# Transformer layer with dilated attention, convolution, routed experts and gated embedding

A Trainium2 kernel in raw Bass, and a series of changes to it. Each change is traced through the code, then its result is given.

The kernel is raw engine code: sync, Pool, Activation, Vector and Tensor blocks each run their own instruction stream, ordered by named semaphores. Phases follow one another over 1024 prompt rows and 32 sample rows cut into nine tiles: input projection, convolution, prompt attention, sample attention, output projection with router, expert blocks and a final gate. `over_tiles` steps each engine through the tiles with two-slot buffers indexed by `a.u`, and four SBUF regions are reused across phases through `view`. PSUM is four pairs of banks: in prompt attention, scores use `bank[0]` and `bank[1]`, transposed probabilities `bk[4]` and `bk[5]`, and outputs `bk[6]` and `bk[7]`. Sixteen head and block turns per head pair follow the shared list `ORDER` on the Tensor, Vector and Activation engines.

## The inputs

The reference program's inputs, by name, type and shape:

~~~text
x_prompt: float32 [1, 1024, 1024]
x_sample: float32 [8, 4, 1024]
cache_k: float32 [1, 8, 2048, 8, 64]
cache_v: float32 [1, 8, 2048, 8, 64]
state_conv: float32 [1, 8, 2, 512]
p_prompt: float32 [1, 1, 1024, 256]
p_sample: float32 [1, 8, 4, 256]
rel_bias: float32 [32, 8]
g_mix: float32 [1, 1024]
w_in: float32 [1, 1024, 3072]
q_gain: float32 [1, 64]
k_gain: float32 [1, 64]
conv_w: float32 [1, 3, 512]
g_out_att: float32 [1, 512]
g_out_conv: float32 [1, 512]
w_out: float32 [1, 1024, 1024]
g_ffn: float32 [1, 1024]
w_router_group: float32 [1, 1024, 4]
w_router_expert: float32 [1, 1024, 32]
w_gate: float32 [1, 32, 1024, 256]
w_up: float32 [1, 32, 1024, 256]
w_down: float32 [1, 32, 256, 1024]
g_ple: float32 [1, 1024]
w_ple_gate: float32 [1, 1024, 1024]
w_ple_proj: float32 [1, 256, 1024]
~~~

## The kernel

This version passes the check below. Parts that the changes do not touch are left out, as marked.

~~~python
import math
from contextlib import ExitStack
import numpy as np
import concourse.bass as bass
from concourse import mybir
F32 = mybir.dt.float32
I32 = mybir.dt.int32
BF16 = mybir.dt.bfloat16
ALU = mybir.AluOpType
ACT = mybir.ActivationFunctionType
AX = mybir.AxisListType
P = 128
D = 1024
SEQ = 1024
NB, NT = 8, 4
SAMP = NB * NT
PT = SEQ // P
TILES = PT + 1
TOK = SEQ + SAMP
H, DH = 8, 64
AD = H * DH
CD = D - AD
MIX = 3 * AD + 3 * CD
PAST = 2048
DC = D // P
CC = CD // P
NG = 4
PATTERNS = ((128, 1), (512, 4), (2048, 16))
NBUCKET, MAXD = 32, 2048
GROUPS, EPG = 4, 8
NE = GROUPS * EPG
FE = 256
PLE = 256
EPS = 1e-6
NEG = -1e30
NEAR, FAR = 512, 96
SK = NEAR + NT * FAR
SKN = SK + SAMP
CAP = 128
NOV = 16
NBLK = NE + NOV
NTH = -(-TOK // CAP)
ZLEN = 1152
RG = GROUPS + NE
def bucket(dist):
    dist = np.maximum(dist, 0)
    half = NBUCKET // 2
    large = half + (np.log(np.maximum(dist, 1) / half) / math.log(MAXD / half) * (NBUCKET - half)).astype(np.int64)
    return np.where(dist < half, dist, np.minimum(large, NBUCKET - 1))
def log_count(dist):
    n = sum(((dist >= 0) & (dist <= w) & (dist % d == 0)).astype(np.int64) for w, d in PATTERNS)
    return np.where(n > 0, np.log(np.maximum(n, 1)), NEG).astype(np.float32)
def constants():
# ... lines 54 to 59 left out
    c["c_log_p"] = np.tile(log_count(dist)[None, :], (H, 1))
# ... lines 61 to 90 left out
    c["c_blk"] = np.tile(np.arange(NOV, dtype=np.float32)[None, :], (P, 1))
    return c
class Tile:
    def __init__(self, t, u, k, rows=P):
        self.t, self.u, self.k, self.rows = t, u, k, rows
        self.first = isinstance(t, int) and t == 0
        self.early = isinstance(t, int) and t < 2
T = TILES
USES = ((TILES + 1) // 2, TILES // 2)
ORDER = [u for i in range(PT // 2) for u in ((0, PT - 1 - i), (1, i), (1, PT - 1 - i), (0, i))]
def tp_uses(n):
    return sum(-(-(i + 1) // 4) for _, i in ORDER[:n])
def fixed(t):
    return Tile(t, t % 2, t // 2, P if t < PT else SAMP)
def over_tiles(eng, step):
    step(None, fixed(0), fixed(1))
    with eng.Fori(0, 3) as i:
        step(Tile(2 * i, 0, i), Tile(2 * i + 1, 1, i), Tile(2 * i + 2, 0, i + 1))
        step(Tile(2 * i + 1, 1, i), Tile(2 * i + 2, 0, i + 1), Tile(2 * i + 3, 1, i + 1))
    step(fixed(6), fixed(7), fixed(8))
    step(fixed(7), fixed(8), None)
def waits_end(eng, seen):
    eng.sem_inc(seen, 1)
def rows_of(prompt, sample, a):
    return sample if a.rows == SAMP else prompt[bass.ds(a.t * P, P), :]
def build(nc, I, O):
    ctx = ExitStack()
    with ctx, nc.allow_non_contiguous_dma(reason="gains and router weights, a few KB"):
        _build(nc, I, O, ctx)
def _build(nc, I, O, ctx):
    sem_cache = {}
    def S(name):
        if name not in sem_cache:
            sem_cache[name] = ctx.enter_context(nc.semaphore(name))
        return sem_cache[name]
    def sb(name, n, dt=F32):
        return ctx.enter_context(nc.sbuf_tensor(name, [P, n], dt))
    brev = nc.dram_tensor("brev_dram", [H, ZLEN], F32).ap()
    m_dram = nc.dram_tensor("m_dram", [TOK, D], F32).ap()
    y_dram = nc.dram_tensor("y_dram", [2 * TOK, D], F32).ap()
    list_dram = nc.dram_tensor("list_dram", [CAP * NBLK, 2], I32).ap()
    def view(region, at, *dims):
        n = int(np.prod(dims))
        v = region[:, at:at + n]
        if len(dims) == 2:
            v = v.rearrange("p (a b) -> p a b", a=dims[0])
        if len(dims) == 3:
            v = v.rearrange("p (a b c) -> p a b c", a=dims[0], b=dims[1])
        return v
# ... lines 140 to 162 left out
    QT = view(R2, 0, NG, SEQ)
    KT = view(R2, 4096, NG, SEQ)
    V = view(R2, 8192, TILES, H, DH + 1)
    yT = view(R3, 0, CC, TOK)
    x_in = [view(R3, 1024 * s, D) for s in range(2)]
    qk_sq = view(R3, 2048, D)
    junk = R3[:, 3072:3072 + 512].bitcast(BF16)
    bp = R4[0:H, 0:ZLEN]
    logp = R4[0:H, 1152:1152 + ZLEN]
    hotp = R4[0:NBUCKET, 2304:2304 + ZLEN]
    hots = R4[:, 3456:3456 + SK + 2 * SAMP]
    relp = R4[0:NBUCKET, 4416:4424]
    relbd = R4[:, 4424:4424 + P]
    st_in = R4[0:16, 4552:4552 + CD]
# ... lines 177 to 185 left out
    KV = [view(R1, 4096 * s, 2, 4, AD) for s in range(3)] + [view(R1, 15872, 2, 4, AD)]
    ktc = view(R1, 12288, NG, SK)
    Z = [view(R1, 15872 + 1024 * s, SEQ) for s in range(4)]
# ... lines 189 to 191 left out
    Eb = [view(R4, 1024 * s, SEQ) for s in range(2)]
    PTb = [view(R4, 2048 + 1024 * s, PT, P) for s in range(2)]
    Es = view(R4, 0, SKN)
    PTs = view(R4, 2048, 9, P)
    qbd = R4[:, 4096:4096 + 512].rearrange("p (b g t h) -> p b g t h", b=4, g=NG, t=NT)
    masked = view(R4, 4608, AD)
    mask = view(R4, 5120, AD)
    sel = view(R4, 5632, 2, SAMP)
    sel_st = view(R4, 5696, SAMP)
    w_out = view(R1, 0, 2 * CC, D)
    gffn = view(R1, 8192, D)
    gple = view(R2, 9216, D)
    w_rt = view(R1, 10240, DC, RG)
    x_re = [view(R1, 10528 + 1024 * s, D) for s in range(2)]
    m_st = [view(R1, 12576 + 1024 * s, D) for s in range(2)]
# ... lines 207 to 213 left out
    def scratch(*dims):
        at = scratch_at[0]
        scratch_at[0] += int(np.prod(dims))
        assert scratch_at[0] <= 26624
        return view(R1, at, *dims)
# ... lines 219 to 233 left out
    SLOTS = [R4[:, 0:6144]] + [R1[:, 6144 * s:6144 * (s + 1)] for s in range(3)]
# ... lines 235 to 266 left out
    bank = [ctx.enter_context(nc.psum_tensor(f"pair{i}", [P, 1024], F32)) for i in range(4)]
# ... lines 268 to 277 left out
    NCONST = 15
    @block.sync
    def _(sp):
        def const(dst, src):
            sp.dma_start(dst, src).then_inc(S("const_in"), 16)
        const(ident[:, :], I["c_ident"])
        const(gmix[:, :], I["g_mix"][0].rearrange("(p c) -> p c", c=DC))
        def load_x(a):
            if not a.early:
                sp.wait_ge(S("xT_full"), 2 * a.t - 2)
            sp.dma_start(x_in[a.u][0:a.rows, :], rows_of(xp, xs, a)).then_inc(S(f"in{a.u}"), 16)
# ... lines 289 to 303 left out
        sp.dma_start(blk[:, :], I["c_blk"]).then_inc(S("code_in"), 16)
        sp.wait_ge(S("relbd_zero"), 1)
        for t in range(NT):
            sp.dma_start(relbd[NBUCKET * t:NBUCKET * (t + 1), :].rearrange("p (b t h) -> p b t h", b=4, t=NT)[:, :, t, :],
                         I["rel_bias"].unsqueeze(1).broadcast_to([NBUCKET, 4, H])).then_inc(S("relbd_in"), 16)
        sp.dma_start(gqk[:, DH:2 * DH], I["k_gain"][0:1, :].broadcast_to([P, DH])).then_inc(S("relbd_in"), 16)
        for c in range(DC):
            sp.dma_start(wA[:, c, :], w_in_r[:, c, 0:3 * AD]).then_inc(S("wA_in"), 16)
        over_tiles(sp, lambda prev, cur, nxt: load_x(nxt) if nxt is not None else None)
        for q in range(CC):
            if q >= 2:
                sp.wait_ge(S("cB_full"), 3 * (q - 1))
            sp.dma_start(wB[q % 2], w_conv_r[:, :, 3:6, q, :]).then_inc(S(f"wB_in{q % 2}"), 16)
        sp.wait_ge(S("prj_full"), 3 * TILES)
        sp.wait_ge(S("brev_out"), 16)
        def load_z(hd, s):
            sp.dma_start(Z[s], bass.AP(brev.tensor, ZLEN * hd, [[1, P], [1, SEQ]])).then_inc(S(f"att_in{s}"), 16)
        for s in range(4):
            load_z(s, s)
        for pair in range(2):
            sp.wait_ge(S("scored"), 16 * (pair + 1))
            for s in (2 * pair, 2 * pair + 1):
                load_z(4 + s, s)
# ... lines 327 to 331 left out
        for g in range(2):
            for kind in range(2):
                for bb in range(4):
# ... lines 335 to 346 left out
                    sp.dma_start(KV[bb][0:FAR, 1, :, :].rearrange("p a d -> p (a d)"),
                                 src[0:16 * FAR, :].rearrange("(p a) d -> p (a d)", a=16)[:, 0:NT * AD]).then_inc(S(f"att_in{bb}"), 16)
        sp.wait_ge(S("sample_done"), 2)
        sp.wait_ge(S("v_out"), 16 * TILES)
# ... lines 351 to 356 left out
        def load_x2(a):
            if not a.early:
                sp.wait_ge(S("h_done"), 2 * a.t - 2)
            sp.dma_start(x_re[a.u][0:a.rows, :], rows_of(xp, xs, a)).then_inc(S(f"in{a.u}"), 16)
        def load_expert(e, s):
            sp.dma_start(SLOTS[s][:, 0:2048], wg_r[e]).then_inc(S(f"w_in{s}"), 16)
            sp.dma_start(SLOTS[s][:, 2048:4096], wu_r[e]).then_inc(S(f"w_in{s}"), 16)
            sp.dma_start(SLOTS[s][:, 4096:6144], wd_r[e]).then_inc(S(f"w_in{s}"), 16)
# ... lines 365 to 408 left out
    def _(pool):
# ... lines 410 to 418 left out
        def xt_copy(a):
            pool.wait_ge(S("xT_done"), 2 * a.t + 2)
            pool.tensor_copy(xT[:, :, bass.ds(a.t * P, a.rows)], xTs[a.u][:, :, 0:a.rows]).then_inc(S("xT_kept"), 1)
        def store_kv(a):
# ... lines 423 to 426 left out
            pool.wait_ge(S("prj_free"), 3 * a.t + 3)
            pool.dma_start(vd.rearrange("r (h d) -> r h d", h=H), V[0:a.rows, a.t, :, 0:DH]).then_inc(S("v_out"), 16)
        def step(prev, cur, nxt):
            if nxt is not None:
                xt_copy(nxt)
            store_kv(cur)
# ... lines 433 to 443 left out
        def copies(a):
            if not a.early:
                pool.wait_ge(S("oC_full"), 2 * a.t - 2)
                pool.wait_ge(S("ss"), a.t + T - 1)
            pool.tensor_copy(at_st[a.u][0:a.rows, :], att[0:a.rows, a.t, :]).then_inc(S("at_copied"), 1)
            pool.tensor_tensor(y_st[a.u][:, :, 0:a.rows], yT[:, :, bass.ds(a.t * P, a.rows)],
                               gconv[:, :].unsqueeze(2).broadcast_to([P, CC, a.rows]), ALU.mult).then_inc(S("y_copied"), 1)
        def store_m(a):
            pool.wait_ge(S("m_done"), a.t + 1)
            pool.dma_start(m_dram[SEQ:TOK, :] if a.rows == SAMP else m_dram[bass.ds(a.t * P, P), :],
                           m_st[a.u][0:a.rows, :]).then_inc(S(f"out{a.u}"), 16)
        pool.wait_ge(S("sample_done"), 2)
        def step_e(prev, cur, nxt):
            if nxt is not None:
                copies(nxt)
            store_m(cur)
        copies(fixed(0))
        over_tiles(pool, step_e)
        pool.wait_ge(S("code_in"), 32)
        pool.wait_ge(S("list_blank"), 16)
        for k in range(2):
            pool.wait_ge(S("pos_done"), k + 1)
            for t in range(TILES):
                n = P if t < PT else SAMP
                pool.indirect_dma_start(out=list_dram, out_offset=bass.IndirectOffsetOnAxis(ap=pos_i[0:n, TILES * k + t:TILES * k + t + 1], axis=0),
                                        in_=code[0:n, 4 * t + 2 * k:4 * t + 2 * k + 2], in_offset=None,
                                        bounds_check=CAP * NBLK - 1, oob_is_err=False).then_inc(S("list_out"), 16)
        pool.memset(xg[0], 0.0).then_inc(S("xg_zero"), 1)
        pool.memset(xg[1], 0.0).then_inc(S("xg_zero"), 1)
        pool.wait_ge(S("list_out"), 16 * 2 * TILES)
        pool.dma_start(lists[0:CAP, :], list_dram.rearrange("(s b) c -> s (b c)", b=NBLK)).then_inc(S("lists_in"), 16)
        pool.wait_ge(S("lists_in"), 16)
        pool.wait_ge(S("out0"), 32 * USES[0])
        pool.wait_ge(S("out1"), 32 * USES[1])
        pool.wait_ge(S("xg_zero"), 2)
        def gather(n, u):
            if not (isinstance(n, int) and n < 2):
                pool.wait_ge(S("rowsT_full"), 2 * n - 2)
            pool.tensor_copy(idx_c[0:CAP, u:u + 1], lists[0:CAP, bass.ds(2 * n, 1)]).then_inc(S("src_idx"), 1)
            pool.wait_ge(S("src_idx"), n + 1)
            waits_end(pool, S("pool_seen"))
            pool.indirect_dma_start(out=xg[u], out_offset=None, in_=m_dram,
                                    in_offset=bass.IndirectOffsetOnAxis(ap=idx_c[0:CAP, u:u + 1], axis=0),
                                    bounds_check=TOK - 1, oob_is_err=False).then_inc(S(f"rows_in{u}"), 16)
        def scatter(n, u, k):
            if not (isinstance(n, int) and n < 2):
                pool.wait_ge(S(f"rows_out{u}"), 16 * k)
            pool.tensor_copy(idx_c[0:CAP, 2 + u:3 + u], lists[0:CAP, bass.ds(2 * n + 1, 1)]).then_inc(S("dst_idx"), 1)
            pool.wait_ge(S("dst_idx"), n + 1)
            pool.wait_ge(S("rows_done"), 2 * n + 2)
            waits_end(pool, S("pool_seen"))
            pool.indirect_dma_start(out=y_dram, out_offset=bass.IndirectOffsetOnAxis(ap=idx_c[0:CAP, 2 + u:3 + u], axis=0),
                                    in_=yo[u], in_offset=None,
                                    bounds_check=2 * TOK - 1, oob_is_err=False).then_inc(S(f"rows_out{u}"), 16)
        def exchange(first, count):
            for n in range(4):
                gather(first + n, n % 2)
# ... lines 501 to 516 left out
        def store(a):
            pool.wait_ge(S("out_done"), a.t + 1)
            pool.dma_start(rows_of(O[0], O[1], a), ot[a.u][0:a.rows, :]).then_inc(S(f"out{a.u}"), 16)
# ... lines 520 to 525 left out
    def _(act):
        def root(out, ss, n):
            return act.activation(out, ss, ACT.Sqrt, bias=eps[0:ss.shape[0], :], scale=1.0 / n)
# ... lines 529 to 537 left out
        def scale_x(a):
            act.wait_ge(S("rs_done"), a.t + 1)
            act.activation(x_in[a.u][0:a.rows, :], x_in[a.u][0:a.rows, :], ACT.Copy,
                           scale=rs_x[0:a.rows, a.u:a.u + 1]).then_inc(S("xn"), 1)
# ... lines 542 to 570 left out
        scale_x(fixed(0))
        def step(prev, cur, nxt):
            if nxt is not None:
                square_x(nxt)
                scale_x(nxt)
            evac_qkv(cur)
            if prev is not None:
                evac_qkT(prev)
# ... lines 579 to 595 left out
        with act.Fori(0, 2) as it:
            for pp in range(2):
                def exp(n):
                    hh, i = ORDER[n]
                    act.wait_ge(S("scored"), 32 * it + 16 * pp + n + 1)
                    w = P * (i + 1)
                    act.activation(Eb[n % 2][:, 0:w], Eb[n % 2][:, 0:w], ACT.Exp, bias=nmax[:, n % 2:n % 2 + 1],
                                   scale=-1.0).then_inc(S("exp_done"), 1)
                t_use = [0]
                def evac_pt(n):
                    hh, i = ORDER[n]
                    act.wait_ge(S("o_full"), 32 * it + 16 * pp + (n - 1 if n >= 2 else 0))
                    for j0 in range(0, i + 1, 4):
                        m = min(4, i + 1 - j0)
                        act.wait_ge(S("tp_full"), 48 * it + 24 * pp + t_use[0] + 1)
                        act.activation(PTb[n % 2][:, j0:j0 + m, :],
                                       bk[4 + t_use[0] % 2].rearrange("p (a b) -> p a b", b=P)[:, 0:m, ::-1],
                                       ACT.Copy).then_inc(S("tp_free"), 1)
                        t_use[0] += 1
# ... lines 615 to 635 left out
        def square_att(a):
# ... lines 637 to 641 left out
            act.wait_ge(S("ss"), a.t + T + 1)
            root(msa[0:a.rows, a.u:a.u + 1], ssa[0:a.rows, a.u:a.u + 1], AD).then_inc(S("ms"), 1)
        def square_h(a):
            act.wait_ge(S("h_done"), 2 * a.t + 2)
            act.activation(junkE[0:a.rows, :], h[0:a.rows, a.t, :], ACT.Square,
                           accum_out=ssh[0:a.rows, a.u:a.u + 1]).then_inc(S("ssh"), 1)
            act.wait_ge(S("ssh"), a.t + 1)
            root(msh[0:a.rows, a.u:a.u + 1], ssh[0:a.rows, a.u:a.u + 1], D).then_inc(S("mean"), 1)
# ... lines 650 to 655 left out
        def step_e(prev, cur, nxt):
            if nxt is not None:
                square_att(nxt)
            if prev is not None:
                evac_mT(prev)
            square_h(cur)
# ... lines 662 to 710 left out
        def step_h(prev, cur, nxt):
            if nxt is not None:
                square_f(nxt)
            gate(cur)
            if nxt is not None:
                evac_hnT(nxt)
# ... lines 717 to 720 left out
    def _(dve):
# ... lines 722 to 733 left out
        dve.wait_ge(S("relbd_in"), 16 * 5)
        dve.tensor_scalar(gqk[:, 0:DH], gqk[:, 0:DH], DH ** -0.5, None, ALU.mult).then_inc(S("gq_done"), 1)
        def rstd(a):
            n, u = a.rows, a.u
            dve.wait_ge(S("ms"), a.t + 1)
            dve.reciprocal(rs_x[0:n, u:u + 1], ms_x[0:n, u:u + 1]).then_inc(S("rs_done"), 1)
        def evac_xT(a):
            n = a.rows
            if not a.early:
                dve.wait_ge(S("prj_full"), 3 * a.t - 3)
                dve.wait_ge(S("xT_kept"), a.t - 1)
            for j in range(2):
                dve.wait_ge(S("xT_full"), 2 * a.t + j + 1)
                ins = dve.tensor_tensor(xTs[a.u][:, 4 * j:4 * j + 4, 0:n],
                                        bk[j].rearrange("p (g n) -> p g n", g=4)[:, :, 0:n],
                                        gmix[:, 4 * j:4 * j + 4].unsqueeze(2).broadcast_to([P, 4, n]), ALU.mult)
                ins.then_inc(S("xT_done"), 1)
        def qk_norm(a):
            n, u = a.rows, a.u
            dve.wait_ge(S("qk_sq"), a.t + 1)
            dve.tensor_reduce(hd_s[0:n, :], qk_sq[0:n, :].rearrange("p (h d) -> p h d", d=DH), AX.X, ALU.add).then_inc(S("hd_sum"), 1)
            dve.wait_ge(S("mean"), a.t + 1)
            dve.reciprocal(hd_q[0:n, :], hd_r[0:n, :]).then_inc(S("rstd"), 1)
            dve.wait_ge(S("rstd"), a.t + 1)
            v = qk[u][0:n, :].rearrange("p (h d) -> p h d", d=DH)
            dve.tensor_tensor(v, v, hd_q[0:n, :].unsqueeze(2).broadcast_to([n, 2 * H, DH]), ALU.mult).then_inc(S("scaled"), 1)
            dve.wait_ge(S("scaled"), a.t + 1)
            w = qk[u][0:n, :].rearrange("p (s h d) -> p s h d", s=2, d=DH)
            dve.tensor_tensor(w, w, gqk[0:n, :].rearrange("p (s d) -> p s d", s=2).unsqueeze(2).broadcast_to([n, 2, H, DH]),
                              ALU.mult).then_inc(S("qk_norm"), 1)
        def step(prev, cur, nxt):
            if nxt is not None:
                rstd(nxt)
                evac_xT(nxt)
            qk_norm(cur)
        dve.wait_ge(S("brev_out"), 16)
        dve.wait_ge(S("gq_done"), 1)
        rstd(fixed(0))
        evac_xT(fixed(0))
        over_tiles(dve, step)
        wj = convw[:, :].rearrange("p (j c) -> p j c", j=3)
        ysv = yT[:, :, SEQ:TOK]
# ... lines 776 to 823 left out
        dve.wait_ge(S("ssc"), 1)
        dve.tensor_copy(ssc[:, 0:PT], bk[7][:, 0:PT]).then_inc(S("ssc"), 1)
        dve.tensor_copy(ssc[0:SAMP, PT:TILES], bk[7][0:SAMP, PT:TILES]).then_inc(S("ssc"), 1)
        dve.wait_ge(S("ssc"), 4)
        dve.reciprocal(rc, rc).then_inc(S("ssc"), 1)
        dve.wait_ge(S("qkT_done"), TILES)
        with dve.Fori(0, 2) as it:
            for pp in range(2):
                base = 32 * it + 16 * pp
                dve.tensor_copy(qst[pp], QT[:, 2 * it + pp, :]).then_inc(S("qst"), 1)
                dve.tensor_copy(kst[pp], KT[:, 2 * it + pp, :]).then_inc(S("qst"), 1)
                def bias(n):
                    hh, i = ORDER[n]
                    w = P * (i + 1)
                    if n < 2:
                        dve.wait_ge(S(f"att_in{2 * pp + hh}"), 16 * (it + 1))
                    dve.wait_ge(S("s_full"), base + n + 1)
                    dve.wait_ge(S("tp_full"), 24 * (2 * it + pp) + (tp_uses(n - 1) if n >= 2 else 0))
                    waits_end(dve, S("dve_seen"))
                    dve.tensor_tensor_reduce(Eb[n % 2][:, 0:w], bank[n % 2][:, 0:w], Z[2 * pp + hh][:, SEQ - w:SEQ], -1.0, 3e38,
                                             ALU.add, ALU.min, nmax[:, n % 2:n % 2 + 1]).then_inc(S("scored"), 1)
                def evac_o(n):
                    hh, i = ORDER[n]
                    dve.wait_ge(S("o_full"), base + n + 1)
                    dve.reciprocal(rden[:, n:n + 1], bk[6 + n % 2][:, DH:DH + 1]).then_inc(S("rden"), 1)
                    dve.wait_ge(S("rden"), base + n + 1)
                    dve.tensor_scalar(att[:, i, bass.ds((4 * it + 2 * pp + hh) * DH, DH)], bk[6 + n % 2][:, 0:DH],
                                      rden[:, n:n + 1], None, ALU.mult).then_inc(S("o_free"), 1)
                bias(0)
                bias(1)
                for n in range(16):
                    if n + 2 < 16:
                        bias(n + 2)
                    if n >= 1:
                        evac_o(n - 1)
                evac_o(15)
        dve.wait_ge(S("o_full"), 64)
        dve.memset(qbd, 0.0).then_inc(S("qbd_zero"), 1)
        dve.memset(att[0:SAMP, PT, :], 0.0).then_inc(S("qbd_zero"), 1)
        dve.wait_ge(S("qbd_zero"), 2)
        dve.wait_ge(S("const_in"), 16 * (NCONST + 2))
        with dve.Fori(0, 2) as g:
            dve.wait_ge(S("ss_done"), 4 * g)
            for hd in range(H):
                gg, lo = hd // 2, 64 * (hd % 2)
                dve.tensor_copy(qbd[lo:lo + 64, :, gg, :, hd],
                                qts[lo:lo + 64, gg, bass.ds(16 * g, 16)].rearrange("p (b t) -> p b t", t=NT)).then_inc(S("qbd"), 1)
            dve.tensor_copy(sel_st, sel[:, g, :]).then_inc(S("qbd"), 1)
            dve.tensor_copy(bias_s[:, SK:SKN], bias_new[:, bass.ds(SAMP * g, SAMP)]).then_inc(S("qbd"), 1)
            for bb in range(4):
                for gg in range(NG):
# ... lines 875 to 882 left out
            dve.wait_ge(S("ss_exp"), g + 1)
            dve.reciprocal(rdens, dens).then_inc(S("rdens"), 1)
            dve.wait_ge(S("rdens"), g + 1)
            dve.wait_ge(S("so_full"), 4 * g + 4)
            dve.scalar_tensor_tensor(masked, bk[6], rdens, mask, ALU.mult, ALU.mult).then_inc(S("masked"), 1)
            dve.wait_ge(S("sum_full"), g + 1)
            dve.tensor_tensor(att[0:SAMP, PT, :], bk[7][0:SAMP, :], att[0:SAMP, PT, :], ALU.add).then_inc(S("sample_done"), 1)
            dve.wait_ge(S("sample_done"), g + 1)
        def ra_of(a):
            n, u = a.rows, a.u
            dve.wait_ge(S("ms"), a.t + T + 1)
            dve.reciprocal(ra[0:n, u:u + 1], msa[0:n, u:u + 1]).then_inc(S("ra_done"), 1)
        def evac_atT(a):
            n = a.rows
            dve.wait_ge(S("atT_full"), a.t + 1)
            dve.tensor_tensor(atT[a.u][:, :, 0:n], bk[4].rearrange("p (g n) -> p g n", g=CC)[:, :, 0:n],
                              gatt[:, :].unsqueeze(2).broadcast_to([P, CC, n]), ALU.mult).then_inc(S("atT_done"), 1)
# ... lines 900 to 924 left out
        def take_logits(a):
            n = a.rows
            dve.wait_ge(S("lg_full"), a.t + 1)
            dve.tensor_copy(lg[0:n, a.t, :], bk[7][0:n, 0:RG]).then_inc(S("logits_done"), 1)
        def step_e(prev, cur, nxt):
            if nxt is not None:
                ra_of(nxt)
                evac_atT(nxt)
            residual(cur)
            make_m(cur)
            if prev is not None:
                take_logits(prev)
# ... lines 937 to 947 left out
        def then(ins):
            seq[0] += 1
            ins.then_inc(S("r_step"), 1)
            dve.wait_ge(S("r_step"), seq[0])
        G2, EE = GROUPS, NE
        iota = misc[:, 0:NE]
        def bc(ap, n):
            return ap.unsqueeze(2).broadcast_to([P, ap.shape[1], n])
# ... lines 956 to 1039 left out
        def hidden(n, u):
            dve.wait_ge(S("silu"), n + 1)
            gbank = bk[2 + u][:, 0:4 * CAP].rearrange("p (s j n) -> p s j n", s=2, j=2)
            dve.tensor_tensor(hT[u], gbank[:, 1], sg[u], ALU.mult).then_inc(S("hidden"), 1)
# ... lines 1044 to 1073 left out
        def finish(a):
# ... lines 1075 to 1083 left out
            dve.tensor_tensor(ot[u][0:n, :], ot[u][0:n, :], h2[u][0:n, :], ALU.add).then_inc(S("out_done"), 1)
        def step_h(prev, cur, nxt):
            if nxt is not None:
                combine(nxt)
            finish(cur)
# ... lines 1089 to 1092 left out
    def _(pe):
# ... lines 1094 to 1096 left out
        for j in range(3):
            mm(bk[4 + j][0:H, 0:384], relp, hotp[:, 384 * j:384 * j + 384], start=True, stop=True).then_inc(S("bias_full"), 1)
        mm(bk[2], relbd, hots[:, 0:512], start=True, stop=True).then_inc(S("bias_full"), 1)
        mm(bk[3][:, 0:SK + 2 * SAMP - 512], relbd, hots[:, 512:SK + 2 * SAMP], start=True, stop=True).then_inc(S("bias_full"), 1)
        for q in range(CC):
            last = pe.transpose(bk[7][:, 16 * q:16 * q + 16], st_in[:, P * q:P * q + P], ident[0:16, 0:16])
        last.then_inc(S("bias_full"), 1)
        def trans_x(a):
            n = a.rows
            pe.wait_ge(S("xn"), a.t + 1)
            if not a.first:
                pe.wait_ge(S("xT_done"), 2 * a.t)
            for j in range(2):
                for c in range(4 * j, 4 * j + 4):
                    last = pe.transpose(bk[j][:, P * (c % 4):P * (c % 4) + n], x_in[a.u][0:n, c:D:DC], ident[0:n, 0:n])
                last.then_inc(S("xT_full"), 1)
        def project(a, part):
            n = a.rows
            if part == 0:
                pe.wait_ge(S("xT_done"), 2 * a.t + 2)
            for s in (part,):
                if not a.first:
                    pe.wait_ge(S("prj_free"), 3 * a.t + s - 2)
                for c in range(DC):
                    if a.first and s == 0:
                        pe.wait_ge(S("wA_in"), 16 * DC)
                    last = mm(bk[4 + s][0:n, :], xTs[a.u][:, c, 0:n], wA[:, c, AD * s:AD * s + AD],
                              start=(c == 0), stop=(c == DC - 1))
                last.then_inc(S("prj_full"), 1)
        def trans_qk(a):
            n = a.rows
            pe.wait_ge(S("qk_norm"), a.t + 1)
            if not a.first:
                pe.wait_ge(S("qkT_free"), a.t)
            for g in range(NG):
                last = pe.transpose(bk[2][:, P * g:P * g + n], qk[a.u][0:n, P * g:P * g + P], ident[0:n, 0:n])
            last.then_inc(S("qkT_full"), 1)
            if not a.first:
                pe.wait_ge(S("qkT_done"), a.t)
            for g in range(NG):
                last = pe.transpose(bk[3][:, P * g:P * g + n], qk[a.u][0:n, AD + P * g:AD + P * g + P], ident[0:n, 0:n])
            last.then_inc(S("qkT_full"), 1)
        pe.wait_ge(S("bias_done"), 7)
        trans_x(fixed(0))
        def step(prev, cur, nxt):
            project(cur, 0)
            project(cur, 1)
            if nxt is not None:
                trans_x(nxt)
            project(cur, 2)
            if prev is not None:
                trans_qk(prev)
        over_tiles(pe, step)
        trans_qk(fixed(8))
        pe.wait_ge(S("ones_set"), 3)
        pe.wait_ge(S("xT_kept"), TILES)
        pe.wait_ge(S("xT_done"), 2 * TILES)
        pe.wait_ge(S("qkT_done"), TILES)
        pe.wait_ge(S("prj_free"), 3 * TILES)
# ... lines 1156 to 1177 left out
            last = mm(bk[7][0:n, t:t + 1], y_sum[:, P * t:P * t + n], ones[:, 0:1], start=True, stop=True)
        last.then_inc(S("ssc_full"), 1)
        pe.wait_ge(S("new_done"), 1)
        pe.wait_ge(S("ssc"), 3)
        pe.wait_ge(S("u_done"), 3 * CC)
        pe.wait_ge(S("y_done"), 3 * CC)
        with pe.Fori(0, 2) as it:
            for pp in range(2):
                base = 32 * it + 16 * pp
                t_use = [0]
                def score(n):
                    hh, i = ORDER[n]
                    lo, w = 64 * hh, P * (i + 1)
                    if n == 0:
                        pe.wait_ge(S("qst"), 4 * it + 2 * pp + 2)
                    pe.wait_ge(S("scored"), base + (n - 1 if n >= 2 else 0))
                    for c0 in range(0, w, 512):
                        m = min(512, w - c0)
                        last = mm(bank[n % 2][:, c0:c0 + m], qst[pp][lo:lo + 64, P * i:P * i + P],
                                  kst[pp][lo:lo + 64, c0:c0 + m], start=True, stop=True)
                    last.then_inc(S("s_full"), 1)
                def trans_p(n):
                    hh, i = ORDER[n]
                    pe.wait_ge(S("exp_done"), base + n + 1)
                    for j0 in range(0, i + 1, 4):
                        m = min(4, i + 1 - j0)
                        if t_use[0] >= 2:
                            pe.wait_ge(S("tp_free"), 48 * it + 24 * pp + t_use[0] - 1)
                        else:
                            pe.wait_ge(S("tp_free"), 48 * it + 24 * pp)
                        for j in range(m):
                            last = pe.transpose(bk[4 + t_use[0] % 2][:, P * j:P * j + P], Eb[n % 2][:, P * (j0 + j):P * (j0 + j) + P], ident[:, :])
                        last.then_inc(S("tp_full"), 1)
                        t_use[0] += 1
                    return t_use[0]
                def weigh(n, uses):
                    hh, i = ORDER[n]
                    pe.wait_ge(S("tp_free"), 48 * it + 24 * pp + uses)
                    if n >= 2:
                        pe.wait_ge(S("o_free"), base + n - 1)
                    else:
                        pe.wait_ge(S("o_free"), base)
                    for j in range(i + 1):
                        last = mm(bk[6 + n % 2][:, 0:DH + 1], PTb[n % 2][:, j, :],
                                  V[:, j, bass.ds(4 * it + 2 * pp + hh, 1), :].rearrange("p a d -> p (a d)"), start=(j == 0), stop=(j == i))
                    last.then_inc(S("o_full"), 1)
                score(0)
                score(1)
                for n in range(16):
                    uses = trans_p(n)
                    if n + 2 < 16:
                        score(n + 2)
                    if n >= 1:
                        weigh(n - 1, last_uses)
                    last_uses = uses
                weigh(15, last_uses)
        pe.wait_ge(S("o_free"), 64)
        with pe.Fori(0, 2) as g:
            for bb in range(4):
                pe.wait_ge(S(f"att_in{bb}"), 32 + 64 * g + 32)
                for gg in range(NG):
                    pe.wait_ge(S("kn_free"), 16 * g + 4 * bb + gg - 1) if (4 * bb + gg) >= 2 else pe.wait_ge(S("st_done"), 3 * g)
                    for r in range(4):
                        last = pe.transpose(bk[2 + gg % 2][:, P * r:P * r + P], KV[bb][:, 0, r, P * gg:P * gg + P], ident[:, :])
# ... lines 1242 to 1268 left out
            last.then_inc(S("st_full"), 1)
            pe.transpose(bk[4][0:SAMP, 0:P], Es[:, SK:SKN], ident[:, :]).then_inc(S("st_full"), 1)
            pe.wait_ge(S("st_done"), 3 * g + 3)
            pe.wait_ge(S("masked"), g)
# ... lines 1273 to 1282 left out
            pe.wait_ge(S("sample_done"), g)
            mm(bk[7][0:SAMP, :], sel_st, masked, start=True, stop=True).then_inc(S("sum_full"), 1)
        def trans_att(a):
            n = a.rows
            pe.wait_ge(S("at_copied"), a.t + 1)
            if not a.first:
                pe.wait_ge(S("atT_done"), a.t)
            for q in range(CC):
                last = pe.transpose(bk[4][:, P * q:P * q + n], at_st[a.u][0:n, P * q:P * q + P], ident[0:n, 0:n])
            last.then_inc(S("atT_full"), 1)
        def out_att(a):
            n = a.rows
            pe.wait_ge(S("atT_done"), a.t + 1)
            for j in range(2):
                if not a.first:
                    pe.wait_ge(S("hA_done"), 2 * a.t + j - 1)
                for q in range(CC):
                    last = mm(bk[j][0:n, :], atT[a.u][:, q, 0:n], w_out[:, q, 512 * j:512 * j + 512], start=(q == 0), stop=(q == CC - 1))
                last.then_inc(S("oA_full"), 1)
        def out_conv(a):
            n = a.rows
            pe.wait_ge(S("y_copied"), a.t + 1)
            for j in range(2):
                if not a.first:
                    pe.wait_ge(S("h_done"), 2 * a.t + j - 1)
                for q in range(CC):
                    last = mm(bk[2 + j][0:n, :], y_st[a.u][:, q, 0:n], w_out[:, CC + q, 512 * j:512 * j + 512], start=(q == 0), stop=(q == CC - 1))
                last.then_inc(S("oC_full"), 1)
        def router(a):
            n = a.rows
            pe.wait_ge(S("m_done"), a.t + 1)
            for j in range(2):
                for c in range(4 * j, 4 * j + 4):
                    last = pe.transpose(bk[5 + j][:, P * (c % 4):P * (c % 4) + n], m_st[a.u][0:n, c:D:DC], ident[0:n, 0:n])
                last.then_inc(S("xT_full"), 1)
        def logits(a):
            n = a.rows
            pe.wait_ge(S("mT_done"), 2 * a.t + 2)
            if not a.first:
                pe.wait_ge(S("logits_done"), a.t)
            for c in range(DC):
                last = mm(bk[7][0:n, 0:RG], mT[a.u][:, c, 0:n], w_rt[:, c, :], start=(c == 0), stop=(c == DC - 1))
            last.then_inc(S("lg_full"), 1)
        def step_e(prev, cur, nxt):
            out_att(cur)
            if nxt is not None:
                trans_att(nxt)
            if prev is not None:
                router(prev)
            out_conv(cur)
            if prev is not None:
                logits(prev)
        pe.wait_ge(S("wout_in"), 16 * (2 * CC + 3))
        pe.wait_ge(S("sample_done"), 2)
        pe.wait_ge(S("ssc"), 5)
        trans_att(fixed(0))
# ... lines 1339 to 1342 left out
        av = r_a.rearrange("p t e -> p (t e)")
        mm(bk[0][:, 0:TILES * NE], ones[:, :], av, start=True, stop=True).then_inc(S("rank_full"), 1)
        mm(bk[1][:, 0:TILES * NE], tri[:, :], av, start=True, stop=True).then_inc(S("rank_full"), 1)
        pe.wait_ge(S("routed"), 1)
        def trans_rows(n, u, k):
            pe.wait_ge(S(f"rows_in{u}"), 16 * (k + 1))
            for j in range(2):
                for c in range(4 * j, 4 * j + 4):
                    last = pe.transpose(bk[j][:, CAP * (c % 4):CAP * (c % 4) + CAP], xg[u][:, c:D:DC], ident[0:CAP, 0:CAP])
                last.then_inc(S("rowsT_full"), 1)
        def up(n, u, s, k4):
            pe.wait_ge(S("rowsT_done"), 2 * n + 2)
            pe.wait_ge(S(f"w_in{s}"), 48 * (k4 + 1))
            for w, side in ((wg[s], 0), (wu[s], 1)):
                for j in range(2):
                    for c in range(DC):
                        last = mm(bk[2 + u][:, CAP * (2 * side + j):CAP * (2 * side + j) + CAP], w[:, c, j:FE:2], xgT[u][:, c, :],
                                  start=(c == 0), stop=(c == DC - 1))
            last.then_inc(S("gu_full"), 1)
        def down(n, u, s):
            pe.wait_ge(S("hidden"), n + 1)
            for j in range(2):
                if not (isinstance(n, int) and n < 2):
                    pe.wait_ge(S("rows_done"), 2 * n - 3 + j)
                for q in range(2):
                    last = mm(bk[4 + 2 * u + j][0:CAP, :], hT[u][:, q, :], wd[s][:, q, 512 * j:512 * j + 512], start=(q == 0), stop=(q == 1))
                last.then_inc(S("y_full"), 1)
        def turn(i, s, begin=False, final=False):
            n = 4 * i + s
            up(n, s % 2, s, i)
            if not final:
                trans_rows(n + 1, 1 - s % 2, 2 * i + (s + 1) // 2)
            if not begin:
                down(n - 1, 1 - s % 2, (s - 1) % 4)
            if final:
                down(n, s % 2, s)
        for s in range(4):
            if s == 0:
                trans_rows(0, 0, 0)
            turn(0, s, begin=(s == 0))
        with pe.Fori(1, NE // 4 - 1) as i:
            for s in range(4):
                turn(i, s)
        for s in range(4):
            turn(NE // 4 - 1, s, final=(s == 3))
        over = pe.value_load(small_i[0:1, 0:1], min_val=0, max_val=NOV)
        with pe.If(over > 0):
            trans_rows(NE, 0, NE // 2)
            for s in range(4):
                turn(NE // 4, s, begin=(s == 0))
            with pe.Fori(NE // 4 + 1, NBLK // 4 - 1) as i:
                for s in range(4):
                    turn(i, s)
            for s in range(4):
                turn(NBLK // 4 - 1, s, final=(s == 3))
        pe.end_ifs()
        def trans_h(a):
            n = a.rows
            pe.wait_ge(S(f"in{a.u}"), 48 * (a.k + 1) + 32 * USES[a.u])
            if not a.first:
                pe.wait_ge(S("pT_done"), a.t)
            for q in range(2):
                last = pe.transpose(bk[6][:, P * q:P * q + n], p_in[a.u][0:n, q:PLE:2], ident[0:n, 0:n])
            last.then_inc(S("pT_full"), 1)
            pe.wait_ge(S("hn_done"), a.t + 1)
            for j in range(2):
                if not a.first:
                    pe.wait_ge(S("mT_done"), 2 * (a.t + T) + j - 1)
                for c in range(4 * j, 4 * j + 4):
                    last = pe.transpose(bk[j][:, P * (c % 4):P * (c % 4) + n], hn[a.u][0:n, c:D:DC], ident[0:n, 0:n])
                last.then_inc(S("xT_full"), 1)
        def gates(a):
            n = a.rows
            pe.wait_ge(S("pT_done"), a.t + 1)
            for j in range(2):
                if not a.first:
                    pe.wait_ge(S("ple_done"), 2 * a.t + j - 1)
                for q in range(2):
                    last = mm(bk[4 + j][0:n, :], pT[a.u][:, q, 0:n], w_pp[:, q, 512 * j:512 * j + 512], start=(q == 0), stop=(q == 1))
                last.then_inc(S("pp_full"), 1)
            pe.wait_ge(S("mT_done"), 2 * (a.t + T) + 2)
            for j in range(2):
                if not a.first:
                    pe.wait_ge(S("gate_done"), 2 * a.t + j - 1)
                for c in range(DC):
                    last = mm(bk[2 + j][0:n, :], hnT[a.u][:, c, 0:n], w_pg[:, c, 512 * j:512 * j + 512], start=(c == 0), stop=(c == DC - 1))
                last.then_inc(S("gate_full"), 1)
        def step_h(prev, cur, nxt):
            gates(cur)
            if nxt is not None:
                trans_h(nxt)
        pe.wait_ge(S("wpg_in"), 16 * (DC + 2))
        trans_h(fixed(0))
        over_tiles(pe, step_h)
OUTS = [(1, SEQ, D), (NB, NT, D), (1, 1, SEQ, H, DH), (1, 1, SEQ, H, DH), (1, 1, 2, CD),
        (1, NB, NT, H, DH), (1, NB, NT, H, DH), (1, NB, 2, CD)]
def kernel(**inputs):
    import concourse.bacc as bacc
    from concourse.bass_utils import run_bass_kernel_spmd as run
    nc = bacc.Bacc("TRN2", target_bir_lowering=False, num_devices=1)
    arrays, I = {}, {}
    for name, a in list(inputs.items()) + list(constants().items()):
        a = np.ascontiguousarray(a)
        arrays[f"in_{name}"] = a
        I[name] = nc.dram_tensor(f"in_{name}", a.shape, mybir.dt.from_np(a.dtype), kind="ExternalInput").ap()
    full = [nc.dram_tensor(f"out_{i}", shape, F32, kind="ExternalOutput").ap() for i, shape in enumerate(OUTS)]
    O = [full[0][0], full[1].rearrange("b t d -> (b t) d"),
# ... lines 1450 to 1456 left out
~~~

## The check

Each version is built for the chip and then run in the instruction-level simulator with its race detector on. The run must end, and the outputs must be finite and agree with the reference within bounds. A version can fail by a data race (a PSUM bank conflict among them), a semaphore race, a deadlock, NaN or inf, wrong values, a read of memory that it has not written, or a refusal by the build. The simulator fills memory that was never written with NaN and refuses most reads of bytes that still belong to an earlier tile.

## Change 1, to the kernel above

This one passes the check and is taken as given; a later change starts from it.

~~~diff
--- before.py
+++ after.py
@@ -167,7 +167,7 @@
     x_in = [view(R3, 1024 * s, D) for s in range(2)]
     qk_sq = view(R3, 2048, D)
     junk = R3[:, 3072:3072 + 512].bitcast(BF16)
-    bp = R4[0:H, 0:ZLEN]
+    bp = R1[0:H, 20736:20736 + ZLEN]
     logp = R4[0:H, 1152:1152 + ZLEN]
     hotp = R4[0:NBUCKET, 2304:2304 + ZLEN]
     hots = R4[:, 3456:3456 + SK + 2 * SAMP]
@@ -307,15 +307,17 @@
             sp.dma_start(relbd[NBUCKET * t:NBUCKET * (t + 1), :].rearrange("p (b t h) -> p b t h", b=4, t=NT)[:, :, t, :],
                          I["rel_bias"].unsqueeze(1).broadcast_to([NBUCKET, 4, H])).then_inc(S("relbd_in"), 16)
         sp.dma_start(gqk[:, DH:2 * DH], I["k_gain"][0:1, :].broadcast_to([P, DH])).then_inc(S("relbd_in"), 16)
-        for c in range(DC):
-            sp.dma_start(wA[:, c, :], w_in_r[:, c, 0:3 * AD]).then_inc(S("wA_in"), 16)
-        over_tiles(sp, lambda prev, cur, nxt: load_x(nxt) if nxt is not None else None)
+        load_x(fixed(1))
+        for part in range(3):
+            sp.dma_start(wA[:, :, AD * part:AD * part + AD],
+                         w_in_r[:, :, AD * part:AD * part + AD]).then_inc(S(f"wA_in{part}"), 16)
+        over_tiles(sp, lambda prev, cur, nxt: load_x(nxt) if prev is not None and nxt is not None else None)
+        sp.wait_ge(S("brev_out"), 16)
         for q in range(CC):
             if q >= 2:
                 sp.wait_ge(S("cB_full"), 3 * (q - 1))
             sp.dma_start(wB[q % 2], w_conv_r[:, :, 3:6, q, :]).then_inc(S(f"wB_in{q % 2}"), 16)
         sp.wait_ge(S("prj_full"), 3 * TILES)
-        sp.wait_ge(S("brev_out"), 16)
         def load_z(hd, s):
             sp.dma_start(Z[s], bass.AP(brev.tensor, ZLEN * hd, [[1, P], [1, SEQ]])).then_inc(S(f"att_in{s}"), 16)
         for s in range(4):
@@ -461,6 +463,8 @@
         over_tiles(pool, step_e)
         pool.wait_ge(S("code_in"), 32)
         pool.wait_ge(S("list_blank"), 16)
+        pool.memset(xg[0], 0.0).then_inc(S("xg_zero"), 1)
+        pool.memset(xg[1], 0.0).then_inc(S("xg_zero"), 1)
         for k in range(2):
             pool.wait_ge(S("pos_done"), k + 1)
             for t in range(TILES):
@@ -468,8 +472,6 @@
                 pool.indirect_dma_start(out=list_dram, out_offset=bass.IndirectOffsetOnAxis(ap=pos_i[0:n, TILES * k + t:TILES * k + t + 1], axis=0),
                                         in_=code[0:n, 4 * t + 2 * k:4 * t + 2 * k + 2], in_offset=None,
                                         bounds_check=CAP * NBLK - 1, oob_is_err=False).then_inc(S("list_out"), 16)
-        pool.memset(xg[0], 0.0).then_inc(S("xg_zero"), 1)
-        pool.memset(xg[1], 0.0).then_inc(S("xg_zero"), 1)
         pool.wait_ge(S("list_out"), 16 * 2 * TILES)
         pool.dma_start(lists[0:CAP, :], list_dram.rearrange("(s b) c -> s (b c)", b=NBLK)).then_inc(S("lists_in"), 16)
         pool.wait_ge(S("lists_in"), 16)
@@ -766,7 +768,6 @@
                 rstd(nxt)
                 evac_xT(nxt)
             qk_norm(cur)
-        dve.wait_ge(S("brev_out"), 16)
         dve.wait_ge(S("gq_done"), 1)
         rstd(fixed(0))
         evac_xT(fixed(0))
@@ -1117,9 +1118,9 @@
             for s in (part,):
                 if not a.first:
                     pe.wait_ge(S("prj_free"), 3 * a.t + s - 2)
+                if a.first:
+                    pe.wait_ge(S(f"wA_in{s}"), 16)
                 for c in range(DC):
-                    if a.first and s == 0:
-                        pe.wait_ge(S("wA_in"), 16 * DC)
                     last = mm(bk[4 + s][0:n, :], xTs[a.u][:, c, 0:n], wA[:, c, AD * s:AD * s + AD],
                               start=(c == 0), stop=(c == DC - 1))
                 last.then_inc(S("prj_full"), 1)
@@ -1431,8 +1432,8 @@
             gates(cur)
             if nxt is not None:
                 trans_h(nxt)
+        trans_h(fixed(0))
         pe.wait_ge(S("wpg_in"), 16 * (DC + 2))
-        trans_h(fixed(0))
         over_tiles(pe, step_h)
 OUTS = [(1, SEQ, D), (NB, NT, D), (1, 1, SEQ, H, DH), (1, 1, SEQ, H, DH), (1, 1, 2, CD),
         (1, NB, NT, H, DH), (1, NB, NT, H, DH), (1, NB, 2, CD)]
~~~

## Change 2, to the kernel above

~~~diff
--- before.py
+++ after.py
@@ -1290,18 +1290,16 @@
             for q in range(CC):
                 last = pe.transpose(bk[4][:, P * q:P * q + n], at_st[a.u][0:n, P * q:P * q + P], ident[0:n, 0:n])
             last.then_inc(S("atT_full"), 1)
-        def out_att(a):
+        def out_proj(a):
             n = a.rows
             pe.wait_ge(S("atT_done"), a.t + 1)
+            pe.wait_ge(S("y_copied"), a.t + 1)
             for j in range(2):
                 if not a.first:
                     pe.wait_ge(S("hA_done"), 2 * a.t + j - 1)
                 for q in range(CC):
                     last = mm(bk[j][0:n, :], atT[a.u][:, q, 0:n], w_out[:, q, 512 * j:512 * j + 512], start=(q == 0), stop=(q == CC - 1))
                 last.then_inc(S("oA_full"), 1)
-        def out_conv(a):
-            n = a.rows
-            pe.wait_ge(S("y_copied"), a.t + 1)
             for j in range(2):
                 if not a.first:
                     pe.wait_ge(S("h_done"), 2 * a.t + j - 1)
@@ -1324,12 +1322,11 @@
                 last = mm(bk[7][0:n, 0:RG], mT[a.u][:, c, 0:n], w_rt[:, c, :], start=(c == 0), stop=(c == DC - 1))
             last.then_inc(S("lg_full"), 1)
         def step_e(prev, cur, nxt):
-            out_att(cur)
             if nxt is not None:
                 trans_att(nxt)
             if prev is not None:
                 router(prev)
-            out_conv(cur)
+            out_proj(cur)
             if prev is not None:
                 logits(prev)
         pe.wait_ge(S("wout_in"), 16 * (2 * CC + 3))
~~~

The change merges `out_att` and `out_conv` into `out_proj`, which each `step_e` on the tensor engine now issues after `trans_att(nxt)` and `router(prev)`. Two things are to be checked: whether `atT[a.u]` is overwritten by `evac_atT` only after the matmuls reading its earlier tile have finished, and whether the waits in `trans_att` and `router` can be met before `out_proj(cur)` is issued.

`atT[a.u]` has two slots, so `evac_atT` for tile t+1 rewrites what the matmuls of tile t-1 read. It first waits for `atT_full` t+2, raised by the last transpose of `trans_att(t+1)`. That transpose is issued in step t, behind `out_proj(t-1)` of step t-1. The Trainium skill's TensorE page states that matmuls, of which a transpose is one, complete in program order, so the old reads are over when the count arrives.

`trans_att(t+1)` waits for `at_copied` t+2 and `atT_done` t+1. Pool's `copies(t+1)` needs `oC_full` 2t, two for each of tiles 0 to t-1, and `ss` T+t, the square of tile t-1. It is queued behind `store_m(t-1)`, which needs `m_done` t. `evac_atT(t)` waits for `trans_att(t)` from step t-1 and stands behind `ra_of(t)`, whose `ms` comes from `square_att(t)`, which the Activation engine issues in its own step t-1.

`router(t-1)` also waits for `m_done` t. The Vector engine calls `residual(cur)` and `make_m(cur)` for tile t-1 in its own step t-1, and `out_proj(t-1)` was issued then. None of these counts needs tensor-engine work later than step t-1, so `out_proj(t)` is always reached.

Verdict: it passes the check.

Result: the version passed the check.

## Change 3, on top of change 1

~~~diff
--- before.py
+++ after.py
@@ -195,9 +195,11 @@
     PTs = view(R4, 2048, 9, P)
     qbd = R4[:, 4096:4096 + 512].rearrange("p (b g t h) -> p b g t h", b=4, g=NG, t=NT)
     masked = view(R4, 4608, AD)
-    mask = view(R4, 5120, AD)
-    sel = view(R4, 5632, 2, SAMP)
-    sel_st = view(R4, 5696, SAMP)
+    mask = view(R4, 5136, AD)
+    sel = view(R4, 5648, 2, SAMP)
+    sel_st = view(R4, 5712, SAMP)
+    vst = [view(r, at, PT, 2, DH + 1) for r, at in ((R1, 14336), (R4, 4096))]
+    OT = [R1[0:DH + 1, 15376 + P * s:15376 + P * (s + 1)] for s in range(2)]
     w_out = view(R1, 0, 2 * CC, D)
     gffn = view(R1, 8192, D)
     gple = view(R2, 9216, D)
@@ -606,7 +608,7 @@
                 t_use = [0]
                 def evac_pt(n):
                     hh, i = ORDER[n]
-                    act.wait_ge(S("o_full"), 32 * it + 16 * pp + (n - 1 if n >= 2 else 0))
+                    act.wait_ge(S("ot_full"), 32 * it + 16 * pp + (n - 1 if n >= 2 else 0))
                     for j0 in range(0, i + 1, 4):
                         m = min(4, i + 1 - j0)
                         act.wait_ge(S("tp_full"), 48 * it + 24 * pp + t_use[0] + 1)
@@ -828,11 +830,15 @@
         dve.wait_ge(S("ssc"), 4)
         dve.reciprocal(rc, rc).then_inc(S("ssc"), 1)
         dve.wait_ge(S("qkT_done"), TILES)
+        def take_pair(pair, pp):
+            dve.tensor_copy(qst[pp], QT[:, pair, :]).then_inc(S("qst"), 1)
+            dve.tensor_copy(kst[pp], KT[:, pair, :]).then_inc(S("qst"), 1)
+            dve.tensor_copy(vst[pp], V[:, 0:PT, bass.ds(2 * pair, 2), :]).then_inc(S("qst"), 1)
         with dve.Fori(0, 2) as it:
             for pp in range(2):
                 base = 32 * it + 16 * pp
-                dve.tensor_copy(qst[pp], QT[:, 2 * it + pp, :]).then_inc(S("qst"), 1)
-                dve.tensor_copy(kst[pp], KT[:, 2 * it + pp, :]).then_inc(S("qst"), 1)
+                if pp == 0:
+                    take_pair(2 * it, 0)
                 def bias(n):
                     hh, i = ORDER[n]
                     w = P * (i + 1)
@@ -843,12 +849,15 @@
                     waits_end(dve, S("dve_seen"))
                     dve.tensor_tensor_reduce(Eb[n % 2][:, 0:w], bank[n % 2][:, 0:w], Z[2 * pp + hh][:, SEQ - w:SEQ], -1.0, 3e38,
                                              ALU.add, ALU.min, nmax[:, n % 2:n % 2 + 1]).then_inc(S("scored"), 1)
+                def copy_ot(n):
+                    dve.wait_ge(S("ot_full"), base + n + 1)
+                    dve.tensor_copy(OT[n % 2], bk[6 + n % 2][0:DH + 1, 0:P]).then_inc(S("ot_copied"), 1)
                 def evac_o(n):
                     hh, i = ORDER[n]
                     dve.wait_ge(S("o_full"), base + n + 1)
-                    dve.reciprocal(rden[:, n:n + 1], bk[6 + n % 2][:, DH:DH + 1]).then_inc(S("rden"), 1)
+                    dve.reciprocal(rden[:, n:n + 1], bk[7][:, DH:DH + 1]).then_inc(S("rden"), 1)
                     dve.wait_ge(S("rden"), base + n + 1)
-                    dve.tensor_scalar(att[:, i, bass.ds((4 * it + 2 * pp + hh) * DH, DH)], bk[6 + n % 2][:, 0:DH],
+                    dve.tensor_scalar(att[:, i, bass.ds((4 * it + 2 * pp + hh) * DH, DH)], bk[7][:, 0:DH],
                                       rden[:, n:n + 1], None, ALU.mult).then_inc(S("o_free"), 1)
                 bias(0)
                 bias(1)
@@ -856,7 +865,13 @@
                     if n + 2 < 16:
                         bias(n + 2)
                     if n >= 1:
-                        evac_o(n - 1)
+                        copy_ot(n - 1)
+                    if n >= 2:
+                        evac_o(n - 2)
+                    if n == 8 and pp == 0:
+                        take_pair(2 * it + 1, 1)
+                copy_ot(15)
+                evac_o(14)
                 evac_o(15)
         dve.wait_ge(S("o_full"), 64)
         dve.memset(qbd, 0.0).then_inc(S("qbd_zero"), 1)
@@ -1190,7 +1205,7 @@
                     hh, i = ORDER[n]
                     lo, w = 64 * hh, P * (i + 1)
                     if n == 0:
-                        pe.wait_ge(S("qst"), 4 * it + 2 * pp + 2)
+                        pe.wait_ge(S("qst"), 6 * it + 3 * pp + 3)
                     pe.wait_ge(S("scored"), base + (n - 1 if n >= 2 else 0))
                     for c0 in range(0, w, 512):
                         m = min(512, w - c0)
@@ -1214,14 +1229,15 @@
                 def weigh(n, uses):
                     hh, i = ORDER[n]
                     pe.wait_ge(S("tp_free"), 48 * it + 24 * pp + uses)
-                    if n >= 2:
-                        pe.wait_ge(S("o_free"), base + n - 1)
-                    else:
-                        pe.wait_ge(S("o_free"), base)
+                    pe.wait_ge(S("ot_copied"), base + (n - 1 if n >= 2 else 0))
                     for j in range(i + 1):
-                        last = mm(bk[6 + n % 2][:, 0:DH + 1], PTb[n % 2][:, j, :],
-                                  V[:, j, bass.ds(4 * it + 2 * pp + hh, 1), :].rearrange("p a d -> p (a d)"), start=(j == 0), stop=(j == i))
-                    last.then_inc(S("o_full"), 1)
+                        last = mm(bk[6 + n % 2][0:DH + 1, 0:P], vst[pp][:, j, hh, :], PTb[n % 2][:, j, :],
+                                  start=(j == 0), stop=(j == i))
+                    last.then_inc(S("ot_full"), 1)
+                def turn_o(n):
+                    pe.wait_ge(S("ot_copied"), base + n + 1)
+                    pe.wait_ge(S("o_free"), base + (n - 1 if n >= 2 else 0))
+                    pe.transpose(bk[6 + n % 2][:, P:P + DH + 1], OT[n % 2], ident[0:DH + 1, 0:DH + 1]).then_inc(S("o_full"), 1)
                 score(0)
                 score(1)
                 for n in range(16):
@@ -1230,8 +1246,12 @@
                         score(n + 2)
                     if n >= 1:
                         weigh(n - 1, last_uses)
+                    if n >= 2:
+                        turn_o(n - 2)
                     last_uses = uses
                 weigh(15, last_uses)
+                turn_o(14)
+                turn_o(15)
         pe.wait_ge(S("o_free"), 64)
         with pe.Fori(0, 2) as g:
             for bb in range(4):
~~~

The change computes attention outputs transposed from a staged `vst`, copies them to `OT`, transposes them back in `turn_o`, and shifts `mask`, `sel` and `sel_st`. Two things are to be checked: whether `vst`, `OT` and the shifted views share no bytes with data still in use, and whether the PSUM bank and columns that `evac_o(n)` reads are those that `turn_o(n)` writes.

`vst[0]` takes 8 × 2 × 65 = 1040 columns, R1 14336 to 15376, and the `OT` slots end at 15632, below `Z` at 15872. `ktc` covers them, but PE enters the sample loop after `pe.wait_ge(S("o_free"), 64)`. `vst[1]` is R4 4096 to 5136; `PTb` ends at 4096 and `mask` now starts at 5136. `qbd` is cleared only after `o_full` 64. Among the printed views, these bytes are kept apart.

`turn_o(n)` writes `bk[6 + n % 2][:, P:P + DH + 1]`, columns 128 to 192. `evac_o(n)` reads columns 0 to 64 of `bk[7]` for every n. When `evac_o(0)` runs, `turn_o(0)` has filled `bk[6]`, while `weigh(1)` has filled `bk[7]` on partitions 0 to 64 only. The `st_in` transposes reach columns 0 to 63 and the `ssc` sums columns 0 to 8. The reciprocal of `bk[7][:, DH:DH + 1]` covers column 64 on all 128 partitions, and no printed line has written that column on partitions 65 to 127.

`weigh(3)`, gated by `ot_copied` base+2, also races with this read, but it stands behind `weigh(2)`, `trans_p(4)` and `score(6)`.

Verdict: it reads memory that it has not written, or goes out of bounds.

Result: the version read memory that it had not written, or went out of bounds.

~~~text
RuntimeError: Attempt to read data for psum tensor pair3 (id: 4) accessed memory that's partially uninitialized
~~~

## Change 4, to the kernel above

~~~diff
--- before.py
+++ after.py
@@ -1110,11 +1110,10 @@
                 for c in range(4 * j, 4 * j + 4):
                     last = pe.transpose(bk[j][:, P * (c % 4):P * (c % 4) + n], x_in[a.u][0:n, c:D:DC], ident[0:n, 0:n])
                 last.then_inc(S("xT_full"), 1)
-        def project(a, part):
-            n = a.rows
-            if part == 0:
-                pe.wait_ge(S("xT_done"), 2 * a.t + 2)
-            for s in (part,):
+        def project(a):
+            n = a.rows
+            pe.wait_ge(S("xT_done"), 2 * a.t + 2)
+            for s in range(3):
                 if not a.first:
                     pe.wait_ge(S("prj_free"), 3 * a.t + s - 2)
                 for c in range(DC):
@@ -1139,11 +1138,9 @@
         pe.wait_ge(S("bias_done"), 7)
         trans_x(fixed(0))
         def step(prev, cur, nxt):
-            project(cur, 0)
-            project(cur, 1)
             if nxt is not None:
                 trans_x(nxt)
-            project(cur, 2)
+            project(cur)
             if prev is not None:
                 trans_qk(prev)
         over_tiles(pe, step)
@@ -1181,12 +1178,13 @@
         pe.wait_ge(S("ssc"), 3)
         pe.wait_ge(S("u_done"), 3 * CC)
         pe.wait_ge(S("y_done"), 3 * CC)
+        order = [(hh, i) for i in range(PT - 1, -1, -1) for hh in range(2)]
         with pe.Fori(0, 2) as it:
             for pp in range(2):
                 base = 32 * it + 16 * pp
                 t_use = [0]
                 def score(n):
-                    hh, i = ORDER[n]
+                    hh, i = order[n]
                     lo, w = 64 * hh, P * (i + 1)
                     if n == 0:
                         pe.wait_ge(S("qst"), 4 * it + 2 * pp + 2)
~~~

The change issues `trans_x(nxt)` before a single three-part `project(cur)` and makes `score` take its head and block from a new list, `order`. Two things are to be checked: whether `xTs` and banks `bk[0]` and `bk[1]` are overwritten only after their readers finish, and whether `score(n)` computes the same head, block and width that `bias`, `exp`, `trans_p`, `weigh` and `evac_o` use for n.

`trans_x(t+1)` waits for `xT_done` 2(t+1), which counts both halves of tile t taken out of `bk[0]` and `bk[1]` by `evac_xT`. `evac_xT(t+1)` rewrites the `xTs` slot of tile t-1 after `prj_full` 3t, three projections for each of tiles 0 to t-1, and `xT_kept` t, Pool's copies of the same tiles. Neither count needs `project(t)`, which now follows, so both buffers are safe.

`ORDER` begins (0, 7), (1, 0), (1, 7), (0, 0); `order` begins (0, 7), (1, 7), (0, 6), (1, 6). Of the sixteen entries only n = 0 agrees. `score(1)` puts head 1, query block 7 into `bank[1]`. `bias(1)` reads its first 128 columns as block 0, and `evac_o(1)` stores the outcome in `att[:, 0, ...]`. `score(2)` fills 896 columns of `bank[0]` for head 0, block 6, while `bias(2)` reads 1024 as head 1, block 7, the last 128 left over from `score(0)`.

Each `score` still raises `s_full` once, and all columns read are written, so nothing blocks. The prompt rows of `att` simply hold wrong attention, and the first output carries it.

Verdict: it gives wrong values.

Result: the version gave wrong values.

~~~text
output 0 (1, 1024, 1024): relative error 5.087e-01 (under 2e-2 is asked for); farthest at (0, 13, 335): 6.11721134185791 for 0.599344789981842
output 1 (8, 4, 1024): relative error 2.254e-06 (under 2e-2 is asked for); farthest at (3, 3, 382): -3.621551513671875 for -3.6215736865997314
output 2 (1, 1, 1024, 8, 64): relative error 1.469e-06 (under 2e-2 is asked for); farthest at (0, 0, 703, 0, 48): -3.818617820739746 for -3.818643093109131
output 3 (1, 1, 1024, 8, 64): relative error 2.306e-06 (under 2e-2 is asked for); farthest at (0, 0, 484, 4, 47): 3.6961400508880615 for 3.696166753768921
output 4 (1, 1, 2, 512): relative error 7.140e-07 (under 2e-2 is asked for); farthest at (0, 0, 0, 57): 3.4004740715026855 for 3.4004673957824707
[cut]
~~~
